# A change to a kernel

A Trainium2 kernel in Tile. Each change is traced through the code before it is run; then its result is given, and at the end why.

## The inputs

From the reference program:

~~~python
D_MODEL = 2048
BATCH = 1
SEQ = 256
DEPTH = 2
N_MIXERS = 2
N_S5 = (DEPTH + 1) // 2
N_CONV = DEPTH // 2
S5_GROUP = 16
S5_GROUPS = D_MODEL // S5_GROUP
S5_STATE = 64
S5_CHUNK = 128
DT_MIN = 1e-3
DT_MAX = 1e-1
CONV_WIDTH = 31
D_FF = ((8 * D_MODEL + 3 * 256 - 1) // (3 * 256)) * 256
ALPHA = (2 * DEPTH) ** 0.25
BETA = (8 * DEPTH) ** -0.25
LN_EPS = 1e-5
N_MOD = 6
kernel_name = 'hybrid_s5_conformer_conv_deepnorm_adaln'
_drawn_inputs = setup_inputs
def setup_inputs(seed: int = 0) -> dict:
    key = jax.random.key(seed)
    ks = jax.random.split(key, 24)
    f32 = jnp.float32
    D, G, P, I, F, W = D_MODEL, S5_GROUPS, S5_STATE, S5_GROUP, D_FF, CONV_WIDTH
    nrm = lambda k, shape, s: jax.random.normal(k, shape, f32) * s
    n_idx = jnp.arange(P, dtype=f32)
    return {
        'x': nrm(ks[0], (BATCH, SEQ, D), 1.0),
        'c': nrm(ks[1], (BATCH, D), 1.0),
        'ada_w': nrm(ks[2], (DEPTH, D, N_MOD * D), 0.1 * D ** -0.5),
        'ada_b': nrm(ks[3], (DEPTH, N_MOD * D), 0.01),
        'ln_g': 1.0 + nrm(ks[4], (DEPTH, 2, D), 0.01),
        'ln_b': nrm(ks[5], (DEPTH, 2, D), 0.01),
        's5_lam_re': -0.5 + nrm(ks[6], (N_S5, G, P), 0.01),
        's5_lam_im': math.pi * n_idx + nrm(ks[7], (N_S5, G, P), 0.01),
        's5_log_dt': jax.random.uniform(ks[8], (N_S5, G), f32, math.log(DT_MIN), math.log(DT_MAX)),
        's5_b_re': nrm(ks[9], (N_S5, G, P, I), (2 * I) ** -0.5),
        's5_b_im': nrm(ks[10], (N_S5, G, P, I), (2 * I) ** -0.5),
        's5_c_re': nrm(ks[11], (N_S5, G, I, P), (2 * P) ** -0.5),
        's5_c_im': nrm(ks[12], (N_S5, G, I, P), (2 * P) ** -0.5),
        's5_d': nrm(ks[13], (N_S5, D), 1.0),
        's5_w_glu': nrm(ks[14], (N_S5, D, 2 * D), BETA * D ** -0.5),
        'cv_w_pw1': nrm(ks[15], (N_CONV, D, 2 * D), D ** -0.5),
        'cv_w_dw': nrm(ks[16], (N_CONV, W, D), W ** -0.5),
        'cv_b_dw': nrm(ks[17], (N_CONV, D), 0.01),
        'cv_norm_g': 1.0 + nrm(ks[18], (N_CONV, D), 0.01),
        'cv_norm_b': nrm(ks[19], (N_CONV, D), 0.01),
        'cv_w_pw2': nrm(ks[20], (N_CONV, D, D), BETA * D ** -0.5),
        'ffn_w_gu': nrm(ks[21], (DEPTH, D, 2 * F), D ** -0.5),
        'ffn_w_down': nrm(ks[22], (DEPTH, F, D), BETA * F ** -0.5),
    }
def setup_inputs(seed=0):
    import zlib
    import numpy as np
    out = dict(_drawn_inputs(seed))
    spreads = {}
    factors = {'ada_b': 6.92,
     'ln_g': 2.769,
     'ln_b': 2.701,
     's5_lam_re': 64.0,
     's5_lam_im': 64.0,
     's5_log_dt': 64.0,
     's5_b_re': 64.0,
     's5_b_im': 64.0,
     's5_c_re': 64.0,
     's5_c_im': 64.0,
     'cv_b_dw': 8.0,
     'cv_norm_g': 64.0,
     'cv_norm_b': 64.0}
    for name, (base, spread) in spreads.items():
        noise = np.random.default_rng([zlib.crc32(name.encode()), seed]).standard_normal(out[name].shape)
        drawn = base * np.exp(spread * noise) if base else spread * noise
        out[name] = __import__('jax').numpy.asarray(drawn.astype(out[name].dtype))
    for name, factor in factors.items():
        out[name] = (out[name] * factor).astype(out[name].dtype)
    return out
~~~

## The kernel

This version passes the check below. Parts that the changes do not touch are left out, as marked.

~~~python
import math
from contextlib import ExitStack
import numpy as np
import concourse.bass as bass
import concourse.tile as tile
from concourse import mybir
from concourse.masks import make_identity
from concourse._compat import with_exitstack
F32 = mybir.dt.float32
F32R = mybir.dt.float32r
I32 = mybir.dt.int32
AF = mybir.ActivationFunctionType
ALU = mybir.AluOpType
ADD, SUB, MUL = ALU.add, ALU.subtract, ALU.mult
PSUM = bass.MemoryType.PSUM
P = 128
D = 2048
NCH = D // P
SEQ = 256
# ... lines 20 to 22 left out
CONV_G = 8
# ... lines 24 to 26 left out
EW = SEQ + 2
NS = 64
GI = 16
NPAIR = 64
# ... lines 31 to 34 left out
def _pi_pieces(bits, count):
    rest, pieces = math.pi / 2, []
    for _ in range(count):
# ... lines 38 to 40 left out
        pieces.append(p)
# ... lines 42 to 44 left out
class Ops:
    def __init__(self, nc, eng, pool, name="ops"):
        self.nc, self.e, self.pool, self.n, self.name = nc, eng, pool, 0, name
# ... lines 48 to 50 left out
        return self.pool.tile(list(shape), dtype, tag=self.name + tag if tag else name, name=name, bufs=bufs or 1)
    def ts(self, out, a, s1, op0, s2=None, op1=None):
        if op1 is None:
            self.e.tensor_scalar(out=out, in0=a, scalar1=s1, scalar2=None, op0=op0)
        else:
            self.e.tensor_scalar(out=out, in0=a, scalar1=s1, scalar2=s2, op0=op0, op1=op1)
# ... lines 57 to 63 stand in the diff
        u = self.tmp(k.shape, I32, tag="exp8")
        self.ts(u, t.bitcast(I32), 23, ALU.logical_shift_left)
        return u.bitcast(F32)
    def exp(self, out, x):
        sh = x.shape
# ... lines 69 to 71 left out
        self.ts(kf, kf, MAGIC, SUB)
        self.stt(r, kf, -0.693359375, xc, MUL, ADD)
        self.stt(r, kf, 2.12194440e-4, r, MUL, ADD)
        self.tt(z, r, r, MUL)
        self.ts(p, r, 1.9875691500e-4, MUL)
        for c in (1.3981999507e-3, 8.3334519073e-3, 4.1665795894e-2, 1.6666665459e-1):
            self.stt(p, p, c, r, ADD, MUL)
        self.stt(p, p, 5.0000001201e-1, z, ADD, MUL)
# ... lines 80 to 82 left out
        self.ts(k1, k1, MAGIC, SUB)
# ... lines 84 to 86 left out
    def sincos(self, s_out, c_out, x):
        sh = x.shape
        m, kf, r, z, sp, cp = (self.tmp(sh) for _ in range(6))
# ... lines 90 to 126 left out
class S5:
    def __init__(self, tc, const, ident, psum, psum_tag, psum2):
        self.psum2 = psum2
        self.tc, self.nc, self.ident = tc, tc.nc, ident
        self.psum, self.ptag = psum, psum_tag
        self.keep_ctx, self.work_ctx, self.mats_ctx = ExitStack(), ExitStack(), ExitStack()
        self.keep = self.keep_ctx.enter_context(tc.tile_pool(name="s5keep", bufs=1))
        self.cm = self.keep.tile([P, 4, NPAIR, GI], F32, name="cm")
        self.sel = self.keep.tile([P, 4, 2, 32], F32, name="sel")
        for q in range(4):
            p = 2 * (q % 2) + q // 2
            self.nc.vector.tensor_copy(out=self.sel[:, q], in_=bc(ident[:, 32 * p:32 * p + 32], 1, 2))
        self.fold = self.keep.tile([P, 32], F32, name="fold")
        for q in range(1, 4):
            self.nc.gpsimd.tensor_tensor(
                out=self.fold, in0=ident[:, 0:32] if q == 1 else self.fold, in1=ident[:, 32 * q:32 * q + 32], op=ADD)
        self.ap = const.tile([P, 2, NPAIR], F32, name="ap")
        self.qm, self.tq = {}, {}
        w = self.mats_ctx.enter_context(tc.tile_pool(name="s5mats", bufs=1, side="right"))
        self.mb = [w.tile([P, 2, 4, 2, 2, GI], F32, name=f"mb{i}") for i in range(2)]
        self.mc = [w.tile([P, 6, 4, 2, GI], F32, name=f"mc{i}") for i in range(2)]
        self.lz = [w.tile([P, 2, 2, P], F32, name=f"lz{i}") for i in range(2)]
        self.bd = [w.tile([P, P], F32, name=f"bd{i}") for i in range(2)]
        self.dd = [w.tile([P, P], F32, name=f"dd{i}") for i in range(2)]
        self.rh = [w.tile([P, 4, 2, HALF], F32, name=f"rho{i}") for i in range(2)]
        for i in range(2):
            for m in (self.mb, self.mc, self.bd, self.rh):
                self.nc.gpsimd.memset(m[i], 0.0)
# ... lines 155 to 201 left out
    def prep(self, pp):
# ... lines 203 to 219 left out
        wt = keep.tile([P, 8, 2, NPAIR], F32, name="wt")
        self.wt, self.half = wt[:, 1:], wt[:, 0]
# ... lines 222 to 252 left out
    def matrices(self, q, engines):
        nc, keep = self.nc, self.keep
        sl = slice(16 * q, 16 * q + 16)
        _, cfr, cfi, ar, ai = (bc(self.par[:, i, sl], 2, GI) for i in range(5))
# ... lines 257 to 284 left out
    def double(self, t, w, j, xt, yt, npair, v):
        n = 1 << j
        src = t[:, :, :, 0:n]
        if n == 1:
            src, xs, ys = t[:, :, :, 0], xt[:, :, :, 0], yt[:, :, :, 0]
            f = [bc(w[:, r, :], 1, 2) for r in range(2)]
        else:
            xs, ys = xt[:, :, :, 0:n], yt[:, :, :, 0:n]
# ... lines 293 to 296 left out
        for out, a, b, op in parts:
            last = v.tensor_tensor(out=out, in0=a, in1=b, op=op)
        return last
    def tables(self, ct, behind=()):
# ... lines 301 to 303 left out
        lo = 4 * (ct % 4)
        order = ExitStack()
# ... lines 306 to 313 left out
        order = ExitStack()
# ... lines 315 to 334 left out
        nc.scalar.copy(out=self.lz[ct % 2].rearrange("p h r b -> p (h r b)"), in_=bb)
# ... lines 336 to 349 left out
        for r_, end in ((0, False), (1, True)):
# ... lines 351 to 413 left out
):
    nc = tc.nc
    const = ctx.enter_context(tc.tile_pool(name="const", bufs=1))
    rawp = ctx.enter_context(tc.tile_pool(name="raw", bufs=4))
# ... lines 418 to 446 left out
    s5 = S5(tc, const, ident, auxp, "aux", pin_ctx.enter_context(tc.tile_pool(name="pin", bufs=2, space=PSUM)))
# ... lines 448 to 455 left out
    X = const.tile([P, NCH, SEQ], F32, name="X")
    c_rep = const.tile([P, NCH, 32], F32, name="c_rep")
    mod1 = const.tile([P, 6, NCH], F32, name="mod1")
    h_all = const.tile([P, 2 * NCH * EW], F32R, name="h")
    c_act = const.tile([P, NCH], F32, name="c_act")
    nc.scalar.activation(out=c_act, in_=c_col, func=AF.Sigmoid)
    nc.vector.tensor_tensor(out=c_act, in0=c_act, in1=c_col, op=MUL)
    nc.vector.tensor_copy(out=c_rep, in_=bc(c_act, 2, 32))
    mod = [const.tile([P, 6, NCH], F32, name="mod0"), mod1]
# ... lines 465 to 472 stand in the diff
            eng.dma_start(r[:, :kn, at:at + n], src[k0 * P:(k0 + kn) * P, c0:c0 + n].rearrange("(k p) n -> p k n", p=P))
            at += n
        return r
    class Later:
        def __init__(self):
            self.now, self.todo = 0, []
        def put(self, units, fn):
            self.todo.append((self.now + units, fn))
        def tick(self):
# ... lines 482 to 484 left out
            for _, fn in due:
# ... lines 486 to 489 left out
    later, turning = Later(), Later()
    def queue_behind(instructions):
        st = ExitStack()
        for i in instructions:
            st.enter_context(tc.issue_after(i.ins))
# ... lines 495 to 505 stand in the diff
            if kk == NCH - 1:
                part = tp.tile([P, 528], F32, tag="adas", name="adas", bufs=1)[:, :512][:, :n]
                nc.scalar.copy(out=part, in_=acc)
            yield
        nb, ch = n // P, c0 // P
        tr = aux("adat")
        for b in range(nb):
            nc.tensor.transpose(tr[:, b * P:(b + 1) * P], part[:, b * P:(b + 1) * P], ident)
        sums = tr[:, 1:1 + nb]
        with queue_behind([s5.ready]):
            nc.vector.tensor_reduce(
                out=sums, in_=tr[:, :n].rearrange("p (b q r) -> p b q r", q=4, r=32)[:, :, :, 0], axis=mybir.AxisListType.X, op=ADD)
        nc.vector.scalar_tensor_tensor(
            out=mod[layer][:, j, ch:ch + nb], in0=sums, scalar=plus_one(j), in1=ab_col[layer][:, 16 * j + ch:16 * j + ch + nb], op0=ADD, op1=ADD)
    class AdaQueue:
        def __init__(self, parts):
            self.todo = [(l, j, b, k) for l, j, b in parts for k in range(NCH if b == 0 else NCH // 2)]
            self.credit = 0.0
            self.rate = 0.0
            self.hold = False
            self.due, self.behind = [], False
        def run(self, marks=()):
# ... lines 528 to 541 left out
        def step(self):
            if not self.todo:
                return lambda: None
            layer, j, b0, k = self.todo.pop(0)
            nb = 4 - b0
            rows, n = 4 // nb, 512 * nb
            r = rawp.tile([P, 4, 512], F32, tag="raw", name="rawa").rearrange("p a b -> p (a b)").rearrange("p (k n) -> p k n", n=n)
# ... lines 549 to 551 left out
        def add(self, layer, j, b0, k, r):
            nb = 4 - b0
            rows, n = 4 // nb, 512 * nb
            if k == 0:
                self.acc = sp_ada.tile([P, D], F32, tag="adaacc", name="adaacc")
            acc = self.acc[:, :n]
            for i in range(rows):
                kk = rows * k + i
                if kk == 0:
                    nc.vector.tensor_scalar(out=acc, in0=r[:, 0], scalar1=c_act[:, 0:1], scalar2=None, op0=MUL)
                else:
                    nc.vector.scalar_tensor_tensor(out=acc, in0=r[:, i], scalar=c_act[:, kk:kk + 1], in1=acc, op0=MUL, op1=ADD)
            if kk < NCH - 1:
                return
            h = 32 * nb
            def total():
                ps = auxp.tile([P, 512], F32, tag="ada", name="adar", bufs=1)
                for b in range(nb):
                    nc.tensor.matmul(ps[32 * b:32 * b + 32, :], ones[:, 0:32], acc[:, 512 * b:512 * b + 512], start=True, stop=True)
                part = tp.tile([P, 528], F32, tag="adas", name="adas", bufs=1)[:, :512]
                nc.scalar.copy(out=part[:h], in_=ps[:h])
                later.put(1, lambda: turned(part))
            def turned(part):
                tr = aux("adat")
                for b in range(4):
                    nc.tensor.transpose(tr[:, b * h:(b + 1) * h], part[:h, b * P:(b + 1) * P], ident[:h, :h])
                nc.vector.scalar_tensor_tensor(
                    out=mod[layer][:, j, 4 * b0:].rearrange("p (b c) -> p c b", c=4),
                    in0=tr[:, :4 * h].rearrange("p (c b r) -> p c b r", b=nb, r=32)[:, :, :, 0],
                    scalar=plus_one(j), in1=ab_col[layer][:, 16 * j + 4 * b0:16 * j + 16].rearrange("p (b c) -> p c b", c=4),
                    op0=ADD, op1=ADD)
            later.put(1, total)
    def inverse_std(v, y, hv, t):
# ... lines 585 to 588 left out
        v.stt(y, t, 1.5849, y, SUB, MUL)
        c = 1.5 ** 0.2
        v.tt(t, y, y, MUL)
        v.tt(t, t, hv, MUL)
        v.stt(hv, t, 5.0 * c ** 2 / 3.0, t, SUB, MUL)
# ... lines 594 to 600 stand in the diff
            for k in range(2):
                nc.tensor.matmul(b[:, :SEQ], ones_m, z[:, k], start=k == 0, stop=k == 1)
            self.shift = self.sp.tile([P, SEQ], F32, tag="lnshift", name="shift", bufs=1)
            nc.scalar.copy(out=self.shift, in_=b[:, :SEQ])
            self.move(z)
        def move(self, z):
            nc.vector.tensor_tensor(out=z, in0=z, in1=bc(self.shift, 1, z.shape[1]), op=SUB)
        def add(self, i, z):
            sq = self.sp.tile([P, 2, SEQ], F32, tag="lnsq", name="lnsq", bufs=2)
            if i == 7 and self.halves:
                self.tail = z, sq
                self.marks = [nc.scalar.activation(out=sq[:, k], in_=z[:, k], func=AF.Square) for k in range(2)]
                return
            nc.scalar.activation(out=sq, in_=z, func=AF.Square)
            s = self.s
            if i == 0:
                self.first = (z, sq)
                return
            a, b = self.first or (s[:, 0], s[:, 1])
            self.first = None
            nc.vector.tensor_tensor(out=s[:, 0], in0=a, in1=z, op=ADD)
            if i == 6 and self.halves:
                self.behind = [lambda: nc.vector.tensor_tensor(out=s[:, 1], in0=b, in1=sq, op=ADD),
                               lambda: nc.vector.tensor_tensor(out=s[:, :, 0], in0=s[:, :, 0], in1=s[:, :, 1], op=ADD)]
            elif i < 7:
                nc.vector.tensor_tensor(out=s[:, 1], in0=b, in1=sq, op=ADD)
            else:
                self.tail = [(64, sq[:, 0]), (64, sq[:, 1])]
# ... lines 629 to 633 left out
        def finish(self, fill=None):
            sp, s = self.sp, self.s
            b = aux("lnsum")
            for k in range(2):
                for q in range(4):
                    t = slice(64 * q, 64 * q + 64)
                    nc.tensor.matmul(b[32 * q:32 * q + 32, 0:P], ones[:, 0:32], s[:, :, k, t], start=k == 0, stop=False)
            for n, (o, a) in enumerate(self.tail):
                for q in range(4):
                    t = slice(64 * q, 64 * q + 64)
                    mm = nc.tensor.matmul(b[32 * q:32 * q + 32, o:o + 64], ones[:, 0:32], a[:, t], start=False, stop=n == len(self.tail) - 1)
            if fill:
                with queue_behind([mm]):
                    next(fill)
            t, hv = (sp.tile([P, 64], F32, tag=n, name=n, bufs=1) for n in ("lnt", "lnhv"))
            yr = sp.tile([P, 2, 64], F32, tag="lny", name="lny", bufs=1)
            y = yr[:, 0]
            v = Ops(nc, nc.vector, sp)
# ... lines 652 to 658 stand in the diff
                mm = nc.tensor.matmul(rv[:, :, 64 * q:64 * q + 64], row_of[:, q, :], yr, start=True, stop=True)
            if fill:
                with queue_behind([mm]):
                    next(fill)
            return r
    def normal(z, r):
        n = z.shape[1]
# ... lines 666 to 690 stand in the diff
            if not feed:
                later.tick()
                ada.tick()
# ... lines 694 to 700 stand in the diff
                if u == 0:
                    with queue_behind(w.marks):
                        feed.start()
                    next(feed.fill, None)
                    feed(0)
                later.tick()
                if u + 1 < len(units):
                    feed(u + 1)
            turning.tick()
            last = u == len(units) - 1
            if u in before:
                before[u]()
            for part in [(b,) for b in range(len(acc))] if last and not in_turn else (tuple(range(len(acc))),):
                order = [(w.hi, k, h) for k in range(kn) for h in range(2)] + [(w.lo, k, 0) for k in range(kn)]
                if last and in_turn:
# ... lines 716 to 721 stand in the diff
                    for bank in part:
                        if wide:
                            nc.tensor.matmul(
                                acc[bank].rearrange("p a b -> p (a b)"), x[:, bank * HALF:(bank + 1) * HALF], wt[:, k], start=first, stop=end)
                            continue
                        for i, m in enumerate(banks[bank]):
# ... lines 728 to 734 stand in the diff
        for k in range(2):
            for t in range(2):
                o = k * SEQ + t * HALF
                nc.tensor.transpose(b[:, o:o + HALF], u[t][:, c0 + k * P:c0 + (k + 1) * P], ident)
        then(b.rearrange("p (k n) -> p k n", n=SEQ))
    def split(src, hi, lo):
        a = nc.scalar.copy(out=hi, in_=src)
        return a, nc.vector.tensor_tensor(out=lo, in0=src, in1=hi.bitcast(F32), op=SUB)
    class Feed:
        def __init__(self, stats, make, fill):
            self.stats, self.make, self.fill = stats, make, fill
            self.marks = []
# ... lines 747 to 756 stand in the diff
        hg, hb = const2.tile([P, NCH], F32, name=name + "g"), const2.tile([P, NCH], F32, name=name + "b")
        nc.vector.tensor_tensor(out=hg, in0=g, in1=sc1, op=MUL)
        nc.vector.tensor_tensor(out=hb, in0=b, in1=sc1, op=MUL)
        nc.vector.tensor_tensor(out=hb, in0=hb, in1=sh, op=ADD)
        return hg, hb
    def scaled(name, v, f):
        t = const2.tile([P, NCH], F32, name=name)
        nc.vector.tensor_scalar(out=t, in0=v, scalar1=f, scalar2=None, op0=MUL)
        return t
    def affine(out_, in_, g, b):
        return nc.scalar.activation(out=out_, in_=in_, func=AF.Identity, scale=g, bias=b)
    class Entry:
        def __init__(self, sp, stats, raw, hg, hb, xg, xb):
            self.sp, self.stats, self.hg, self.hb, self.xg, self.xb = sp, stats, hg, hb, xg, xb
            raw = raw.rearrange("p (k a n) -> p k a n", a=2, n=EW)
            self.hi, self.lo = raw[:, :, 0], raw[:, :, 1]
            for j, v in enumerate((hg, hb)):
                nc.scalar.copy(out=self.hi[:, :, SEQ + j], in_=v)
                nc.vector.tensor_tensor(out=self.lo[:, :, SEQ + j], in0=v, in1=self.hi[:, :, SEQ + j].bitcast(F32), op=SUB)
        def split(self, i):
            for ch in (2 * i, 2 * i + 1):
                g, hi = self.hg[:, ch:ch + 1], self.hi[:, ch, 0:SEQ]
# ... lines 779 to 787 left out
        def make(self, u):
            for i in (2 * u, 2 * u + 1):
                s2 = slice(2 * i, 2 * i + 2)
                h = self.sp.tile([P, 2, SEQ], F32, tag="hf", name="hf", bufs=2)
                for k in range(2):
                    ch = 2 * i + k
                    affine(h[:, k], X[:, ch], self.hg[:, ch:ch + 1], self.hb[:, ch:ch + 1])
                last = split(h, hh[:, s2], hl[:, s2])
                later.put(9 + i, lambda i=i: self.back(i))
            return last
        def panel(self, wsrc, segs, ahead, wp, then):
            sp = self.sp
            acc = [accp.tile([P, 2, SEQ], F32, tag="acc", name="acc").rearrange("p a b -> p (a b)") for _ in range(2)]
            acc += [aux("acc"), auxp.tile([P, 512], F32, tag="ada", name="acc", bufs=1)]
            w = ready.pop(0)
            last = []
            for u in range(4):
                coming = Unit(wp, wsrc, 4 * u + 4, 4, segs) if u < 3 else None
                order = [(wt, k, xx) for wt, xx in ((w.hi, self.hi), (w.lo, self.hi), (w.hi, self.lo)) for k in range(4)]
# ... lines 807 to 832 left out
            def final():
                nonlocal last
                with queue_behind(newest.marks):
                    held_back[:] = last = self.make(3)
            def constants():
                held_back.clear()
                cols = sp.tile([P, 4, 2], F32, tag="ecol", name="ecol", bufs=1)
                ts = [sp.tile([P, 2, SEQ], F32, tag="sg", name="sg", bufs=2) for _ in range(2)]
                with queue_behind([*last, *newest.marks]):
# ... lines 842 to 846 left out
                then([(ts[m // 2][:, m % 2], cols[:, m, 1:2], ts[m // 2]) for m in range(4)])
            later.put(4, final)
            turning.put(4, constants)
    def entry_gated(a, b, sp):
        s = sp.tile([P, SEQ], F32, tag="h0", name="h0", bufs=1)
# ... lines 852 to 858 stand in the diff
            if stats and stats.behind:
                with queue_behind([done]):
                    stats.behind.pop(0)()
        if stats is None:
            return
        i, z = ch // 2, X[:, ch:ch + 2]
        if i == 0:
            later.put(1, lambda: stats.begin(z))
            later.put(1, lambda: stats.add(0, z))
            for p in range(1, 8):
# ... lines 869 to 874 stand in the diff
        segs = [(off, 256), (width + off, 256)]
        if entry:
            def from_entry(vs):
                for i in range(2):
                    entry_gated(vs[i], vs[2 + i], sp)
                then(vs[0][2])
            entry.panel(wsrc, segs, [(256, 256), (width + 256, 256)], kw["wp"], from_entry)
            ada.credit = -3.0
            return
        acc = gemm(wsrc, 0, NCH, segs, xh, banks=((0, 2), (1, 3)), wide=wide, **kw)
        t = sp.tile([P, 2, SEQ], F32, tag="sg", name="sg", bufs=2)
        for i, ab in enumerate(acc):
            nc.scalar.activation(out=t[:, i], in_=ab[:, 1], func=AF.Sigmoid)
            nc.vector.tensor_tensor(out=t[:, i], in0=ab[:, 0], in1=t[:, i], op=MUL)
        if wide:
            turning.put(2, lambda: turned([t[:, 0], t[:, 1]], 0, then))
        else:
            then(t)
    def add_later(ys, gt, ch, stats, sp):
        yt = [sp.tile([P, 2, SEQ], F32, tag="sg", name="yt", bufs=2).rearrange("p a b -> p (a b)") for _ in range(2)]
        nc.scalar.copy(out=yt[0], in_=ys[0].rearrange("p a b -> p (a b)"))
# ... lines 896 to 898 left out
    def gu_cols(f):
        return [(f * P, 256), (DFF + f * P, 256)]
    class Output:
        def __init__(self, sp, g):
            self.sp, self.g = sp, g
            self.banks, self.xg = {}, {}
        def start(self):
            raw = rawp.tile([P, 4, 512], F32, tag="raw", name="lng").rearrange("p a b -> p (a b)")[0:3]
# ... lines 907 to 917 left out
        def rows_hi_hi_lo(self, raw):
            gb, lo = self.gr, ident[0:3, 2:3]
            hi = self.sp.tile([3, 1], F32, tag="lom", name="lom", bufs=1)
# ... lines 921 to 926 left out
        def scale(self, i, tag):
# ... lines 928 to 934 left out
                    b = auxp.tile([P, 512], F32, tag="ada", name="out", bufs=1)
# ... lines 936 to 938 left out
                    b = accp.tile([P, 2, SEQ], F32, tag="acc", name="out").rearrange("p a b -> p (a b)")
# ... lines 940 to 948 left out
        def finish(self, stats):
# ... lines 950 to 953 left out
            with tc.manual_schedule(engines={mybir.EngineType.PE}):
                b = accp.tile([P, 2, SEQ], F32, tag="acc", name="lnsum").rearrange("p a b -> p (a b)")
# ... lines 956 to 961 left out
                hi = sp.tile([P, 2], F32R, tag="lnmh", name="lnmh", bufs=1)
# ... lines 963 to 988 left out
            made = None
            for n in (0, 1, 2, 3, 4, 5, 6, 7):
                t, q, cols = place(n)
                bk, o, std = self.bank(t, q), self.o[:, n], y[:, t:t + 1]
                with queue_behind([made] if made else []):
# ... lines 994 to 996 left out
                    else:
                        made = nc.vector.scalar_tensor_tensor(out=o, in0=bk, scalar=std, in1=self.b[:, cols], op0=MUL, op1=ADD)
# ... lines 999 to 1001 left out
    def ffn(layer, gt, stats, wp, sp, fp, entry, ahead=None, output=None, follow=None):
        f0, out = 0, None
        for part, nf in enumerate((24, 20)):
# ... lines 1005 to 1028 left out
            for q in range(4):
# ... lines 1030 to 1037 left out
                    acc = [accp.tile([P, 2, SEQ], F32, tag="acc", name="acc") for _ in range(2)]
                    alone = {"acc": acc + [aux("acc").rearrange("p (a b) -> p a b", b=SEQ)], "banks": ((0, 1), (2,), (3,)), "apart": True}
                ys = gemm(ffn_w_down[layer], f0, nf, [(512 * q, 512)], chunks(f2), wp, ahead=ahead if last else None, wide=not last, **alone)
                if alone:
                    ys = [ys[0], (ys[1][:, 0], ys[2][:, 0])]
# ... lines 1043 to 1053 left out
    hh, hl = h2[:, :, 0], h2[:, :, 1]
    xh = chunks(h2)
# ... lines 1056 to 1066 left out
        for _ in range(n):
# ... lines 1068 to 1082 left out
    for i, _ in enumerate(s5.turn_mats()):
# ... lines 1084 to 1088 left out
    for j, s5.ready in enumerate(s5.quarter(0, nc.vector)):
# ... lines 1090 to 1107 left out
        return nc.scalar.copy(out=hmod[:, :, :, sk], in_=b[:, 0:4 * n].rearrange("p (h j k) -> p h j k", h=2, j=2))
# ... lines 1109 to 1125 left out
    def gelu(ct, u, y):
        vv, uu = y, u.rearrange("p (t c) -> p t c", t=2)
        def first(behind):
            nc.scalar.activation(out=uu, in_=vv, func=AF.Square, scale=math.sqrt(0.044715))
        def second(behind):
# ... lines 1131 to 1133 left out
        def third(behind):
            g = w.tile([P, SEQ], F32, tag="gl", name="gl", bufs=1)
            with queue_behind(behind):
                last = nc.vector.tensor_tensor(out=g.rearrange("p (t c) -> p t c", t=2), in0=uu, in1=vv, op=MUL)
# ... lines 1138 to 1148 left out
    tabs, held, coming = {}, None, None
# ... lines 1150 to 1152 left out
    def start_dense():
        nonlocal const2, wp
        const2 = ctx.enter_context(tc.tile_pool(name="const2", bufs=1, reuse_waits="tile"))
        wp = mctx.enter_context(tc.tile_pool(name="w", bufs=2, reuse_waits="tile"))
# ... lines 1157 to 1167 left out
    with tc.manual_schedule(engines={mybir.EngineType.PE}):
# ... lines 1169 to 1171 left out
        coming = 0, u, s5.drive(0, uh)
        with queue_behind([s5.last]):
            s5.factors()
        for _ in mats:
            pass
        ada_units(plan[0])
        for ct in range(NCH - 1):
# ... lines 1179 to 1194 left out
            coming = ct + 1, u, s5.drive(ct + 1, uh)
# ... lines 1196 to 1210 left out
    accp = None
    def last_scan():
# ... lines 1213 to 1216 left out
        accp = ctx.enter_context(tc.tile_pool(name="acc", bufs=4, space=PSUM))
# ... lines 1218 to 1224 left out
    ada = AdaQueue([(0, 3, 2), (0, 4, 0), (0, 5, 0)] + [(1, j, 0) for j in range(5)] + [(1, 5, 2)])
# ... lines 1226 to 1261 left out
    with mctx:
        sp = mctx.enter_context(tc.tile_pool(name="s", bufs=1, reuse_waits="tile"))
        sp_ada = mctx.enter_context(tc.tile_pool(name="ada", bufs=1, reuse_waits="tile"))
        stats = Stats("ln00", sp)
        def enter(name, stats, i, k, raw, pairs):
            layer, j = (i, 3) if k == 0 else (i + 1, 0)
# ... lines 1268 to 1276 left out
        bank = auxp.tile([P, 512], F32, tag="ada", name="acc", bufs=1)
        first = {"acc": [b.rearrange("p (a b) -> p a b", b=SEQ) for b in (aux("acc"), bank)], "before": {1: last_scan, 2: lambda: held_back.append(s5.end), 3: s5_end}}
        wide_raws = ExitStack()
        for i in range(8):
            if i == 1:
                raws[:] = [rawp] * 2 + [wide_raws.enter_context(tc.tile_pool(name="raw6", bufs=4, reuse_waits="tile"))] * 4
            if i == 7:
                raws[:] = [rawp]
                wide_raws.close()
                fp = f0ctx.enter_context(tc.tile_pool(name="f0", bufs=1, reuse_waits="tile"))
                raw = entry_raw(fp)
                entry = enter("f0", stats, 0, 0, raw, 7)
            with ExitStack() as order:
                if i == 0:
                    order.enter_context(tc.manual_schedule(engines={mybir.EngineType.PE}))
                gated(s5_w_glu[0], 256 * i, D, sp, lambda t, i=i: residual(t, mod[0][:, 2], 2 * i, stats), wp=wp, wide=i < 7,
                      ahead=(ffn_w_gu[0], gu_cols(0)) if i == 7 else None, **(first if i == 0 else {}))
# ... lines 1294 to 1299 left out
        ada.hold = False
        entry.split(7)
        stats = Stats("ln01", sp)
        ada.rate, ada.behind = 0.77, True
# ... lines 1304 to 1307 left out
        cp = cvctx.enter_context(tc.tile_pool(name="cv", bufs=1, reuse_waits="tile"))
        V = cp.tile([P, NCH, SEQ], F32, name="V")
        LP = WIDTH - 1 + SEQ + 1
        LS = 4 * CONV_G - 4 + SEQ
# ... lines 1312 to 1318 left out
        cstats = Stats("cln", sp)
        ada.rate = 0.25
# ... lines 1321 to 1328 left out
        def taps_matrix(c):
            lw = cp.tile([P, 4, CONV_G, 32], F32, tag="lw", name="lw", bufs=3)
# ... lines 1331 to 1334 left out
        def conv_in(i, t):
# ... lines 1336 to 1341 left out
            vs = [cp.tile([P, 4, LS], F32, tag="vs", name="vs", bufs=3) for _ in range(1 if mine else 2)]
# ... lines 1343 to 1348 left out
            else:
                later.put(wait - 3, to_scratch)
                later.put(wait - 2, lambda: conv_copies(scr[i], vs))
            for k, v in enumerate(vs):
                lw = taps_matrix(ch + k)
                later.put(wait + k, lambda k=k, v=v, lw=lw: conv_out(ch + k, v, lw))
# ... lines 1355 to 1358 left out
            for m in range(0, WIDTH, n):
                js = list(range(m, min(m + n, WIDTH)))
                later.put(begin + m // n, lambda js=js: conv_taps(ch + 1, acc, z[1], js, 0, js[-1] == WIDTH - 1))
        def half(k, ahead=None):
            c = 14 + k
            acc = gemm(cv_w_pw1[0], 0, NCH, [(P * c, P), (D + P * c, P)], xh, wp, banks=((1,), (0,)), wide=False, step=8, ahead=ahead)
            s = sp.tile([P, 2, SEQ], F32, tag="sg", name="sg", bufs=2)[:, 0]
            z = pad[1][:, k]
            nc.scalar.activation(out=s, in_=acc[0][:, 0], func=AF.Sigmoid)
            nc.vector.tensor_tensor(
                out=z[:, WIDTH - 1:LP - 1].rearrange("p (c t) -> p t c", t=2), in0=acc[1][:, 0].rearrange("p (t c) -> p t c", t=2),
                in1=s.rearrange("p (t c) -> p t c", t=2), op=MUL)
            v, lw = cp.tile([P, 4, LS], F32, tag="vs", name="vs", bufs=3), taps_matrix(c)
            if k == 0:
                nc.sync.dma_start(scr[7][:, :1], pad[1][:, :1])
                later.put(1, lambda: conv_copies(scr[7], [v]))
            return z, v, lw
        def conv_end(first, second):
            (_, v0, lw0), (z, v1, lw1) = first, second
            acc0, acc1 = (aux("conv")[:, :SEQ] for _ in range(2))
            conv_groups(acc0, v0, lw0, CONV_G, range(2))
            conv_spread(z, v1)
            conv_groups(acc0, v0, lw0, CONV_G, range(2, CONV_G))
            conv_groups(acc1, v1, lw1, V_FROM // 4)
            sums = cp.tile([P, SEQ], F32, tag="vacc", name="vacc", bufs=2)
            conv_taps(15, sums, z, list(range(V_FROM, WIDTH)), V_FROM, True)
            o, a, shift = V[:, 14].rearrange("p (t c) -> p c t", t=2), acc0.rearrange("p (c t) -> p c t", t=2), cstats.shift.rearrange("p (t c) -> p c t", t=2)
# ... lines 1386 to 1393 stand in the diff
            for j in js:
                a = sums[(j - begin) % 2]
                if j == begin:
                    nc.vector.tensor_scalar(out=a, in0=z[:, j:j + SEQ], scalar1=w[:, j:j + 1], scalar2=cb_col[:, ch:ch + 1], op0=MUL, op1=ADD)
                elif j == begin + 1 and ch == 3:
                    nc.vector.tensor_scalar(out=a, in0=z[:, j:j + SEQ], scalar1=w[:, j:j + 1], scalar2=None, op0=MUL)
                elif j == begin + 1:
                    shift = cstats.shift.rearrange("p (t c) -> p c t", t=2)
                    nc.vector.scalar_tensor_tensor(out=pairs(a), in0=pairs(z[:, j:j + SEQ]), scalar=w[:, j:j + 1], in1=shift, op0=MUL, op1=SUB)
# ... lines 1403 to 1406 left out
            if ch == 15:
                nc.vector.tensor_tensor(out=acc, in0=acc, in1=V[:, ch], op=ADD)
                return
            y = sp.tile([P, SEQ], F32, tag="h0", name="conv", bufs=1)
            nc.vector.tensor_tensor(out=y, in0=acc, in1=V[:, ch], op=ADD)
            o = V[:, ch].rearrange("p (t c) -> p c t", t=2)
# ... lines 1413 to 1427 left out
                b = accp.tile([P, 2, SEQ], F32, tag="acc", name="spread").rearrange("p a b -> p (a b)")[:, :LS]
# ... lines 1429 to 1431 left out
        def conv_groups(acc, vs, lw, n, part=None):
            for g in part or range(n):
                for q in range(4):
                    nc.tensor.matmul(
                        acc[32 * q:32 * q + 32, :], lw[:, q, g, :], vs[:, q, 4 * g:4 * g + SEQ], start=g == 0, stop=g == n - 1)
        def conv_out(ch, vs, lw):
            acc = aux("conv")[:, :SEQ]
            conv_groups(acc, vs, lw, CONV_G)
            o, a = V[:, ch].rearrange("p (t c) -> p c t", t=2), acc.rearrange("p (c t) -> p c t", t=2)
            if ch < 2:
                nc.vector.tensor_scalar(out=o, in0=a, scalar1=cb_col[:, ch:ch + 1], scalar2=None, op0=ADD)
                if ch == 1:
                    later.put(1, lambda: cstats.begin(V[:, 0:2]))
                    later.put(1, lambda: cstats.add(0, V[:, 0:2]))
                return
            nc.vector.scalar_tensor_tensor(
                out=o, in0=a, scalar=cb_col[:, ch:ch + 1], in1=cstats.shift.rearrange("p (t c) -> p c t", t=2), op0=ADD, op1=SUB)
            there(ch)
        for i in range(7):
# ... lines 1451 to 1472 stand in the diff
            for k in range(2):
                ch = 2 * i + k
                gcol, bcol = cg_col[:, ch:ch + 1], cnb_col[:, ch:ch + 1]
                nc.scalar.activation(out=h[:, k], in_=V[:, ch], func=AF.Sigmoid, scale=gcol, bias=bcol)
                m1 = affine(V[:, ch], V[:, ch], gcol, bcol)
# ... lines 1478 to 1509 stand in the diff
                cvctx.close()
                fp = f1ctx.enter_context(tc.tile_pool(name="f1", bufs=1, reuse_waits="tile"))
        ada.hold = False
        stats = Stats("ln11", sp, halves=True)
        ada.rate = 0.5
        output = Output(sp, ln_gb(1, 1)[0])
        ffn(1, mod[1][:, 5], stats, wp, sp, fp, entry, output=output)
        output.finish(stats)
        f1ctx.close()
_INS = ["x", "c", "ada_w", "ada_b", "ln_g", "ln_b", "s5_lam_re", "s5_lam_im", "s5_log_dt", "s5_b_re", "s5_b_im",
        "s5_c_re", "s5_c_im", "s5_d", "s5_w_glu", "cv_w_pw1", "cv_w_dw", "cv_b_dw", "cv_norm_g", "cv_norm_b",
        "cv_w_pw2", "ffn_w_gu", "ffn_w_down"]
def kernel(**inputs):
# ... lines 1523 to 1526 left out
    for name in _INS:
        a = np.ascontiguousarray(inputs[name])
        arrays[f"in_{name}_dram"] = a
        args.append(nc.dram_tensor(f"in_{name}_dram", a.shape, mybir.dt.from_np(a.dtype), kind="ExternalInput").ap())
    args.append(nc.dram_tensor("out_0_dram", (1, SEQ, D), F32, kind="ExternalOutput").ap())
# ... lines 1532 to 1535 left out
~~~

## The check

Each version is built for the chip and then run in the instruction-level simulator with its race detector on. The run must end, and the outputs must be finite and agree with the reference within bounds. A version can fail by a data race, a semaphore race, a deadlock, NaN or inf, wrong values, a read of memory that it has not written, or a refusal by the build. The simulator fills memory that was never written with NaN and refuses most reads of bytes that still belong to an earlier tile. Tile gives a tile its slot at its first write; tiles of one tag take their slots in the order in which the code first writes them, while other ready work may be reordered; a deadlock over slots is found when the kernel is built. The race detector takes semaphore waits and drains, with what follows from them, as order. Queue order serves between TensorE's matmuls and transposes, except in the row-tile case below; on another engine it does not order a compute instruction's write after an earlier compute instruction's read, whatever the distance. It also counts as data races, when nothing orders them, two engines on one PSUM bank and 32-partition quadrant, reads included; two matmuls from different row tiles of one tiling mode into one bank and quadrant; and two Pool instructions in which different Q7 cores both read or both write the same 16 partitions, the cores being counted from each operand's start partition. A wait on an engine's compute instruction covers its earlier compute instructions. Most reads of SBUF or PSUM bytes last written under another tensor's name are refused, padding included.

## Change 1, to the kernel above

~~~diff
--- before.py
+++ after.py
@@ -57,7 +57,7 @@
     def tt(self, out, a, b, op):
         return self.e.tensor_tensor(out=out, in0=a, in1=b, op=op)
     def stt(self, out, a, s, b, op0, op1):
-        self.e.scalar_tensor_tensor(out=out, in0=a, scalar=s, in1=b, op0=op0, op1=op1)
+        return self.e.scalar_tensor_tensor(out=out, in0=a, scalar=s, in1=b, op0=op0, op1=op1)
     def pow2(self, k):
         t = self.tmp(k.shape, tag="exp7")
         self.ts(t, k, MAGIC + 127.0, ADD)
@@ -465,8 +465,9 @@
     raws = [rawp]
     def load_unit(src, k0, kn, segs, eng=nc.sync):
         r = raws[0].tile([P, 4, 512], F32, tag="raw", name="raw")
-        if kn > 4:
-            r = r.rearrange("p a b -> p (a b)").rearrange("p (k n) -> p k n", k=kn)
+        width = sum(n for _, n in segs)
+        if width != 512:
+            r = r.rearrange("p a b -> p (a b)").rearrange("p (k n) -> p k n", n=width)
         raws.append(raws.pop(0))
         at = 0
         for c0, n in segs:
@@ -495,11 +496,11 @@
         return st
     def plus_one(j):
         return 0.0 if j in (0, 3) else 1.0
-    def ada_block(layer, j, c0, n):
+    def ada_block(layer, j, c0, n, loads=()):
         acc = auxp.tile([P, 512], F32, tag="ada", name="ada", bufs=1)[:, :n]
         kn = 2048 // n
         for u in range(NCH // kn):
-            r = load_unit(ada_w[layer], kn * u, kn, [(j * D + c0, n)])
+            r = loads[u] if u < len(loads) else load_unit(ada_w[layer], kn * u, kn, [(j * D + c0, n)])
             for k in range(kn):
                 kk = kn * u + k
                 nc.tensor.matmul(acc[32 * (k % 4):32 * (k % 4) + 32, :], c_rep[:, kk, :], r[:, k, :], start=kk < 4, stop=kk >= NCH - 4)
@@ -594,7 +595,7 @@
         v.stt(y, hv, 1.25 * c ** 4, y, ADD, MUL)
     class Stats:
         def __init__(self, name, sp, halves=False):
-            self.sp, self.halves, self.behind = sp, halves, []
+            self.sp, self.halves, self.behind, self.then = sp, halves, [], None
             self.s = sp.tile([P, 2, 2, SEQ], F32, tag="lns", name=name + "_s", bufs=1)
         def begin(self, z):
             b = aux("shift")
@@ -652,7 +653,10 @@
             nc.scalar.activation(out=t, in_=b[:, 0:64], func=AF.Square, scale=math.sqrt(0.5) / D)
             v.stt(hv, b[:, 64:P], 0.5 / D, t, MUL, SUB)
             inverse_std(v, y, hv, t)
-            v.stt(yr[:, 1], b[:, 0:64], 1.0 / D, y, MUL, MUL)
+            end = v.stt(yr[:, 1], b[:, 0:64], 1.0 / D, y, MUL, MUL)
+            if self.then:
+                with queue_behind([end]):
+                    self.then()
             r = aux("lnrep")
             rv = r.rearrange("p (a t) -> p a t", t=SEQ)
             for q in range(4):
@@ -666,25 +670,36 @@
         nc.vector.tensor_tensor(out=z, in0=z, in1=bc(r[:, :SEQ], 1, n), op=MUL)
         return nc.vector.tensor_tensor(out=z, in0=z, in1=bc(r[:, SEQ:], 1, n), op=SUB)
     class Unit:
-        def __init__(self, wp, wsrc, k0, kn, segs, behind=()):
-            r = load_unit(wsrc, k0, kn, segs)
+        def __init__(self, wp, wsrc, k0, kn, segs, behind=(), raw=None):
+            r = load_unit(wsrc, k0, kn, segs) if raw is None else raw
             self.hi = wp.tile([P, 4, 512], F32R, tag="whi", name="whi")
             self.lo = wp.tile([P, 4, 512], F32R, tag="wlo", name="wlo")
+            width = sum(n for _, n in segs)
+            hi, lo = self.hi, self.lo
+            if width != 512:
+                self.hi, self.lo = (t.rearrange("p a b -> p (a b)").rearrange("p (k n) -> p k n", n=width) for t in (hi, lo))
+            if raw is not None:
+                self.raw = raw
+                return
+            if width != 512:
+                r = r.rearrange("p k n -> p (k n)").rearrange("p (a b) -> p a b", a=4)
             with queue_behind([*behind, *held_back]):
-                if kn > 4:
-                    r = r.rearrange("p k n -> p (k n)").rearrange("p (a b) -> p a b", a=4)
                 ks = slice(0, min(kn, 4))
-                m1 = nc.scalar.copy(out=self.hi[:, ks], in_=r[:, ks])
-                m2 = nc.vector.tensor_tensor(out=self.lo[:, ks], in0=r[:, ks], in1=self.hi[:, ks].bitcast(F32), op=SUB)
-            if kn > 4:
-                self.hi, self.lo = (t.rearrange("p a b -> p (a b)").rearrange("p (k n) -> p k n", k=kn) for t in (self.hi, self.lo))
+                m1 = nc.scalar.copy(out=hi[:, ks], in_=r[:, ks])
+                m2 = nc.vector.tensor_tensor(out=lo[:, ks], in0=r[:, ks], in1=hi[:, ks].bitcast(F32), op=SUB)
             self.marks = [m1, m2]
             nonlocal newest
             newest = self
+        def split_hi(self):
+            for k, r in enumerate(self.raw):
+                nc.scalar.copy(out=self.hi[:, k], in_=r)
+        def split_lo(self, k):
+            m = nc.vector.tensor_tensor(out=self.lo[:, k], in0=self.raw[k], in1=self.hi[:, k].bitcast(F32), op=SUB)
+            self.marks = [m, m]
     ready, held_back, newest = [], [], None
     def gemm(wsrc, k0, kch, segs, x2, wp, feed=None, ahead=None, banks=((0, 1), (2, 3)), before={}, acc=None, wide=True, apart=False, step=4):
         in_turn = acc is not None and not apart
-        acc = acc or [accp.tile([P, 2, SEQ], F32, tag="acc", name="acc") for _ in range(2)]
+        acc = acc or [accp.tile([P, 2, SEQ], F32, tag="acc", name="acc") for _ in range(len(banks))]
         units = list(range(0, kch, step))
         for u, u0 in enumerate(units):
             kn = min(step, kch - u0)
@@ -694,7 +709,7 @@
             if ready:
                 w = ready.pop(0)
             else:
-                w = Unit(wp, wsrc, k0 + u0, kn, segs, feed.marks if feed and u == 1 else ())
+                w = Unit(wp, wsrc, k0 + u0, kn, segs, feed.marks if feed else ())
             if not feed:
                 ada.run(w.marks[1:] if ada.behind else ())
             if feed:
@@ -716,6 +731,8 @@
                     order.sort(key=lambda o: o[1])
                 if feed:
                     order = [(wt, k, h) for wt, h in ((w.hi, 0), (w.lo, 0), (w.hi, 1)) for k in range(kn)]
+                    if u == 0:
+                        order = [(wt, k, 0) for k in range(kn) for wt in (w.hi, w.lo)] + [(w.hi, k, 1) for k in range(kn)]
                 for n, (wt, k, h) in enumerate(order):
                     x = x2(u0 + k)[:, h]
                     first, end = u == 0 and n == 0, last and n == len(order) - 1
@@ -728,7 +745,7 @@
                             nc.tensor.matmul(
                                 acc[bank][:, i], wt[:, k, m * P:(m + 1) * P], x, start=first and i == 0, stop=end and i == len(banks[bank]) - 1)
         if ahead:
-            ready.append(Unit(wp, ahead[0], 0, 4, ahead[1]))
+            ready.append(Unit(wp, ahead[0], 0, 2048 // sum(n for _, n in ahead[1]), ahead[1]))
         return acc
     def turned(u, c0, then):
         b = aux("turned")
@@ -747,10 +764,7 @@
         def start(self):
             self.r = self.stats.finish(self.fill)
         def __call__(self, u):
-            for i in (2 * u, 2 * u + 1):
-                marks = self.make(i, self.r)
-                if i == 1:
-                    self.marks = marks
+            self.marks = self.make(u, self.r)
     def chunks(t):
         return lambda k: t[:, k]
     def fold(name, g, b, sc1, sh):
@@ -852,7 +866,7 @@
         nc.vector.tensor_scalar(out=b[0], in0=b[0], scalar1=b[1], scalar2=None, op0=SUB)
         nc.scalar.activation(out=s, in_=b[0], func=AF.Sigmoid)
         nc.vector.scalar_tensor_tensor(out=a[0], in0=a[0], scalar=a[1], in1=s, op0=SUB, op1=MUL)
-    def residual(y, gt, ch, stats=None):
+    def residual(y, gt, ch, stats=None, soon=False):
         for k in range(2):
             done = nc.vector.scalar_tensor_tensor(
                 out=X[:, ch + k], in0=y[k] if type(y) is tuple else y[:, k], scalar=gt[:, ch + k:ch + k + 1], in1=X[:, ch + k], op0=MUL, op1=ADD)
@@ -869,6 +883,8 @@
                 later.put(1 if p == 1 else 2 + p % 2, lambda p=p: stats.move(X[:, 2 * p:2 * p + 2]))
         elif i == 1 and later.todo:
             later.put(1, lambda: stats.add(1, z))
+        elif soon:
+            later.put(i, lambda: stats.add(i, z))
         else:
             stats.add(i, z)
     def gated(wsrc, off, width, sp, then, entry=None, wide=True, **kw):
@@ -1386,8 +1402,9 @@
             nc.vector.scalar_tensor_tensor(out=o, in0=a, scalar=cb_col[:, 14:15], in1=shift, op0=ADD, op1=SUB)
             cstats.last(0, V[:, 14])
             o, a, b = V[:, 15].rearrange("p (t c) -> p c t", t=2), *(x.rearrange("p (c t) -> p c t", t=2) for x in (acc1, sums))
-            nc.vector.tensor_tensor(out=o, in0=a, in1=b, op=ADD)
+            made = nc.vector.tensor_tensor(out=o, in0=a, in1=b, op=ADD)
             cstats.last(1, V[:, 15])
+            return made
         def conv_taps(ch, acc, z, js, begin, last):
             w, sums = taps[ch], (acc, V[:, ch])
             pairs = lambda x: x.rearrange("p (c t) -> p c t", t=2)
@@ -1451,22 +1468,33 @@
             ada.hold = i > 5
             gated(cv_w_pw1[0], 256 * i, D, sp, lambda t, i=i: conv_in(i, t), entry if i == 0 else None, wp=wp)
         first = half(0)
-        second = half(1, (cv_w_pw2[0], [(0, 512)]))
+        second = half(1, (cv_w_pw2[0], [(0, 1024)]))
+        loads = [load_unit(ada_w[1], 4 * u, 4, [(5 * D, 512)]) for u in range(4)]
         later.flush()
+        spare = [cp.tile([P, 4, CONV_G, 32], F32, tag="lw", name="raw2", bufs=3).rearrange("p a b c -> p (a b c)"),
+                 cp.tile([P, 4, LS], F32, tag="vs", name="raw2", bufs=3).rearrange("p a b -> p (a b)")[:, :1024]]
+        for k, t in enumerate(spare):
+            nc.sync.dma_start(t, cv_w_pw2[0][(2 + k) * P:(3 + k) * P, 0:1024])
+        coming = Unit(wp, None, 2, 2, [(0, 1024)], raw=spare)
+        ready.append(coming)
+        coming.split_hi()
+        coming.split_lo(0)
+        coming.split_lo(1)
         with tc.manual_schedule(engines={mybir.EngineType.PE}):
-            conv_end(first, second)
+            made = conv_end(first, second)
         def swish(i, r):
             s2 = slice(2 * i, 2 * i + 2)
-            if i == 0:
+            if i < 2:
                 h = sp.tile([P, 2, SEQ], F32, tag="hf", name="hf", bufs=2)
-                for ch in range(2):
+                for k in range(2):
+                    ch = 2 * i + k
                     gcol, bcol = cg_col[:, ch:ch + 1], cnb_col[:, ch:ch + 1]
                     normal(V[:, ch:ch + 1], r)
-                    m1 = nc.scalar.activation(out=h[:, ch], in_=V[:, ch], func=AF.Sigmoid, scale=gcol, bias=bcol)
+                    m1 = nc.scalar.activation(out=h[:, k], in_=V[:, ch], func=AF.Sigmoid, scale=gcol, bias=bcol)
                     nc.vector.tensor_scalar(out=V[:, ch], in0=V[:, ch], scalar1=gcol, scalar2=bcol, op0=MUL, op1=ADD)
-                    nc.vector.tensor_tensor(out=h[:, ch], in0=h[:, ch], in1=V[:, ch], op=MUL)
-                    m2 = nc.vector.tensor_copy(out=hh[:, ch], in_=h[:, ch])
-                    nc.vector.tensor_tensor(out=hl[:, ch], in0=h[:, ch], in1=hh[:, ch].bitcast(F32), op=SUB)
+                    nc.vector.tensor_tensor(out=h[:, k], in0=h[:, k], in1=V[:, ch], op=MUL)
+                    m2 = nc.vector.tensor_copy(out=hh[:, ch], in_=h[:, k])
+                    nc.vector.tensor_tensor(out=hl[:, ch], in0=h[:, k], in1=hh[:, ch].bitcast(F32), op=SUB)
                 return m1, m2
             normal(V[:, s2], r)
             h = sp.tile([P, 2, SEQ], F32, tag="hf", name="hf", bufs=2)
@@ -1478,32 +1506,35 @@
             nc.vector.tensor_tensor(out=h, in0=h, in1=V[:, s2], op=MUL)
             return split(h, hh[:, s2], hl[:, s2])
         def fill():
-            blocks = [ada_block(1, 5, 0, 512), ada_block(1, 5, 512, 512)]
+            blocks = [ada_block(1, 5, 0, 512, loads), ada_block(1, 5, 512, 512)]
             units = [b for b in blocks for _ in range(4)]
             for n in (3, 2):
                 for _ in range(n):
                     next(units.pop(0))
                 yield
-            for i, b in enumerate(units + blocks):
-                later.put(1 + i, lambda b=b: next(b, None))
+            later.put(2, lambda: next(blocks[0], None))
+            for i, b in enumerate(units + blocks[1:]):
+                later.put(4 + i, lambda b=b: next(b, None))
         feed = Feed(cstats, swish, fill())
         ada.hold = False
         ada.finish(1, 2)
         stats = Stats("ln10", sp)
-        ada.rate = 0.6
+        ada.rate = 0.9
         f1ctx = ExitStack()
-        for q in range(4):
+        for q in (0, 2, 3):
             if q == 3:
                 ada.hold = True
                 raw = entry_raw(fp)
                 entry = enter("f1", stats, 1, 0, raw, 6)
-            wide = q in (1, 2)
-            ys = gemm(cv_w_pw2[0], 0, NCH, [(512 * q, 512)], xh, wp, feed if q == 0 else None,
-                      ahead=(ffn_w_gu[1], gu_cols(0)) if q == 3 else None, wide=wide)
+            wide = q == 2
+            kw = {"feed": feed, "banks": ((0, 1), (2, 3), (4, 5), (6, 7)), "step": 2} if q == 0 else {}
+            ys = gemm(cv_w_pw2[0], 0, NCH, [(512 * q, 512 if q else 1024)], xh, wp,
+                      ahead=(ffn_w_gu[1], gu_cols(0)) if q == 3 else None, wide=wide, **kw)
             if wide:
                 add_later(ys, mod[1][:, 2], 4 * q, stats, sp)
-            for i in range(0 if wide else 2):
-                residual(ys[i], mod[1][:, 2], 4 * q + 2 * i, stats)
+                continue
+            for i, y in enumerate(ys):
+                residual(y, mod[1][:, 2], 4 * q + 2 * i, stats, q == 0 and i > 1)
                 if q == 3:
                     entry.split(6 + i)
             if q == 0:
~~~

### Trace

1. The hunks in order.
 - `stt` returns its instruction.
 - `load_unit` reshapes the `raw` tile (tag `raw`, 2048 floats per partition) by summed width.
 - `ada_block` may take preloaded `loads`.
 - `Stats` gains `then`; `finish` keeps `end`.
 - `Unit` reshapes `hi`/`lo` (tags `whi`, `wlo`) by width, accepts `raw`, and gains `split_hi`/`split_lo`.
 - `gemm` makes `len(banks)` `acc` tiles, passes `feed.marks` for every unit, reorders the u = 0 matmuls, and computes the ahead unit's kn as `2048 // sum`.
 - `Feed.__call__` makes one pair per unit.
 - `residual` gains `soon`.
 - `conv_end` returns `made`.
 - The cv_w_pw2 part prefetches a 1024-column unit, four `ada_w` raws, and two spares in the `lw`/`vs` tags; `swish` treats i < 2 per chunk.
 - `fill` retimes its steps; the q loop becomes 0, 2, 3, with q = 0 using four banks and step 2.

2. `stt`, `then` and `made`. `self.then` starts as None and no printed line sets it, so `if self.then` does nothing where visible. `made` has no printed reader. These hunks issue the same instructions as before.

3. `load_unit` shapes. Width 512: kn = 4, tile left as [P,4,512]. Width 256, as in `half` (`segs` P + P, step 8): reshaped to [P,8,256], as before. Width 1024: `rearrange("p (k n) -> p k n", n=1024)` gives [P,2,1024]. The DMA writes `r[:, :2, 0:1024]`, the whole 2048 floats. The source rows are k0·128 to (k0+2)·128. The raw load is complete.

4. `gemm` for q = 0. `segs` is `[(0, 1024)]`, `step` 2, NCH 16: eight units of kn = 2. `banks` has four pairs, so four `acc` tiles are taken from a pool of `bufs=4`. Each matmul reads `wt[:, k, m * P:(m + 1) * P]` with k in 0..1 and m in 0..7, so columns reach 1024 of a width-1024 view: inside bounds. Each output is `acc[bank][:, i]`, 256 floats, two to a bank. `first and i == 0` keeps one start per bank. The u = 0 order starts with (hi, 0, 0) and has twice kn entries of half 0, then kn of half 1: six, matching the three products.

5. What is in `ready`? `half(1, (cv_w_pw2[0], [(0, 1024)]))` ends with `Unit(wp, ahead[0], 0, 2048 // 1024, ahead[1])`, hence kn = 2 for k0 = 0. Then `coming` (k0 = 2, raw = spare) is appended. So u = 0 pops the ahead unit, u = 1 pops `coming`, and u = 2..7 build new units with kn = 2. With `bufs=2`, unit 2 takes unit 0's slots once its matmuls release them.

6. Does a kn = 2 `Unit` write all that is read? Width is 1024, so `hi, lo = self.hi, self.lo` keeps the original [P,4,512] tiles while `self.hi`/`self.lo` become [P,2,1024] views. `r` is rearranged to `a=4`, that is [P,4,512]. Then `ks = slice(0, min(kn, 4))` = slice(0, 2).

7. Running `nc.scalar.copy(out=hi[:, ks], in_=r[:, ks])`: rows 0 and 1 of 512, elements 0..1023. In the [P,2,1024] view that is k = 0 alone. Elements 1024..2047, which are k = 1, get no write. The subtraction into `lo[:, ks]` covers the same half. Earlier shapes: kn = 8 gives min 4, the whole tile; kn = 4 likewise. Only the new kn = 2 leaves a half untouched, since ks counts 512-wide rows while kn counts 1024-wide ones.

8. Who else might write the second half? `split_hi`/`split_lo` run only for `coming`, whose own tiles they fill row by row (k = 0 and 1, 1024 each). For the ahead unit, `__init__` holds the only writes visible, and its matmuls are straight from `w.hi`, `w.lo`. In u = 0 the order has (w.hi, 1, 0), reading `wt[:, 1, 0:128]` = elements 1024..1151 of `whi`. Those bytes in the slot were last written by an earlier `whi` tile, one of the units of `half(1)`, and never under this tile. That read is refused by the simulator.

9. Correcting one possible escape: could those bytes count as the same tile, since all are named `whi`? Each `Unit` calls `wp.tile`, a new tile, and the slot passes from one to the next at the first write. The leftover bytes belong to the earlier tile. Even without the refusal, stale weights would make half the contraction wrong.

10. Does something fail earlier? The spares: `lw` holds 4·8·32 = 1024 floats, exactly `raw2`'s width; `vs` holds 4·LS with LS = 28 + 256 = 284, so 1136, cut to 1024. Each spare is first written by DMA. v1, from `half(1)`, has its only visible write in `conv_spread(z, v1)`, after the spare. With three `vs` slots, v0, the spare and v1 fit once chunk 12's tile and the earlier ones are released. `split_hi` reads both spares fully written, in fp32, from SBUF. No cycle appears here.

11. Raw slots: `loads` are four tiles, and `rawp` has `bufs=4`. The ahead unit's raw is read by its own splits, so it can be released. The loads are read by `ada_block` matmuls in `fill`, three steps at the first `next`, and one more of block 0 plus the first of block 1 at the second. Unit 2's load follows `next(feed.fill, None)`, so those readers precede it. The lines of `ada_block`'s loop shown yield per u. The `ada` bank with `bufs=1` passes to block 1 after block 0's copy to `part`. No build-time deadlock is seen.

12. `Feed` and `swish`: `feed(0)` makes chunks 0 and 1, which are x2(0), x2(1) for u = 0; `feed(u + 1)` keeps one ahead up to u = 7, chunks 14 and 15. `residual` takes four ys at ch 0, 2, 4, 6. `soon` delays statistics for i = 2, 3 through `later`. Closed by those indices.

13. Weighing: shapes are legal for the build and no cycle over slots is visible. The half-written `whi`/`wlo` is certain on every schedule, first met at the u = 0 matmuls of the q = 0 gemm, and repeated in units 2 to 7. The forecast is a refused read of bytes not written by this tile.

Verdict before the run: it reads memory that it has not written, or goes out of bounds (chance of passing: 3 in 100).

### Result

The version read memory that it had not written, or went out of bounds.

~~~text
RuntimeError: Attempt to read data for sbuf tensor whi_11938 (id: 1230) accessed memory that's potentially conflicting with
  - whi_11748 (line 675, id: 1223)
~~~

## Trying a fix

Steps 6 to 8 found it. `whi_11938` is the tile of the 1024-wide ahead unit, and `whi_11748`, opened at line 675, likely a `half(1)` unit before it in that slot. The slice must count 512-wide rows of the data: `kn * width // 512`.

~~~diff
--- before.py
+++ after.py
@@ -685,5 +685,5 @@
                 r = r.rearrange("p k n -> p (k n)").rearrange("p (a b) -> p a b", a=4)
             with queue_behind([*behind, *held_back]):
-                ks = slice(0, min(kn, 4))
+                ks = slice(0, kn * width // 512)
                 m1 = nc.scalar.copy(out=hi[:, ks], in_=r[:, ks])
                 m2 = nc.vector.tensor_tensor(out=lo[:, ks], in0=r[:, ks], in1=hi[:, ks].bitcast(F32), op=SUB)
~~~

The slice becomes 4 rows for kn = 2 at width 1024, for kn = 8 at 256 and for kn = 4 at 512, so both splits fill every tile that the matmuls read; the two older shapes keep their bounds. No tile or instruction is added. What remains is a hidden fault: the four `loads` hold all of `rawp` until `fill` runs, and `ada.finish(1, 2)`, left out in part, may ask for a slot before that. The spares look sound, so passing is likely. Chance of passing: 83 in 100.

The patched version passed the check.

The pass confirms that the one-line slice cures the fault: the reads that it hid met no refusal, and the outputs agree. It adds no order and gives up no part of the change; no other printed slice needs mending. The feared wait for `raw` slots gave no deadlock. The forecast's "fill every tile that the matmuls read" is too wide, since `split_hi` and `split_lo` fill the tiles of `coming`. The patched version was not run on a chip.

## Why change 1 failed

The rule, from the check's description, is that most reads of bytes that still belong to an earlier tile are refused, as this one was. Before the change `kn` was 4 at width 512 or 8 at width 256, and `min(kn, 4)` filled all four rows of 512 in either case. By the code, a chip would multiply by leftover weights (not run).

The trace in hindsight. Step 7 decided it, with step 8 carrying the unwritten half to the u = 0 matmuls. Step 9 is false in its count: "stale weights would make half the contraction wrong". The unit built from `spare` is filled by `split_hi` and `split_lo`, so the odd chunk fails in units 0 and 2 to 7: seven of sixteen chunks. Step 10 rests partly on the body of `conv_spread`; step 11's reading of the `ada_block` loop holds, since the diff and the kernel lines after it print that loop whole, with one `yield` per `u`. The slots that steps 10 and 11 weigh gave no deadlock at the build, as those steps expected, and the patched version showed no second fault.

To carry over. When a change gives a reshaped tile a new row width, recompute every slice that counts rows in the old shape and check that the written elements cover those the consumers read through the new view.
